# A change to a kernel

A Trainium2 kernel in Tile. Each change is traced through the code before it is run; then its result is given, and at the end why.

## The inputs

From the reference program:

~~~python
D_MODEL = 1024
BATCH = 1
SEQ = 1024
DEPTH = 1
N_MIXERS = 2
MLSTM_HEADS = 4
MLSTM_DQK = D_MODEL // (2 * MLSTM_HEADS)
MLSTM_DV = D_MODEL // MLSTM_HEADS
MLSTM_QK = MLSTM_HEADS * MLSTM_DQK
MLSTM_V = MLSTM_HEADS * MLSTM_DV
MLSTM_IN = 2 * MLSTM_QK + 2 * MLSTM_V + 2 * MLSTM_HEADS
CHUNK = 64
SCONV_WIDTH = D_MODEL
CONV_K = 3
D_FF = 2816
EPS = 1e-6
kernel_name = "xlstm_shortconv_convffn_hybrid"
_drawn_inputs = setup_inputs
def setup_inputs(seed: int = 0) -> dict:
    key = jax.random.key(seed)
    ks = jax.random.split(key, 24)
    f32 = jnp.float32
    def nrm(k, shape, scale):
        return jax.random.normal(k, shape, f32) * scale
    def gain(k, shape):
        return 1.0 + 0.02 * jax.random.normal(k, shape, f32)
    b_i = 0.1 * jax.random.normal(ks[3], (MLSTM_HEADS,), f32)
    b_f = 3.0 + 0.5 * jax.random.normal(ks[4], (MLSTM_HEADS,), f32)
    return {
        "x": jax.random.normal(ks[0], (BATCH, SEQ, D_MODEL), f32),
        "l0_norm_mix": gain(ks[1], (D_MODEL,)),
        "l0_mlstm_w_in": nrm(ks[2], (D_MODEL, MLSTM_IN), D_MODEL ** -0.5),
        "l0_mlstm_b_gates": jnp.concatenate([b_i, b_f]),
        "l0_mlstm_head_norm": gain(ks[5], (MLSTM_HEADS, MLSTM_DV)),
        "l0_mlstm_w_out": nrm(ks[6], (MLSTM_V, D_MODEL), MLSTM_V ** -0.5),
        "l0_norm_ffn": gain(ks[7], (D_MODEL,)),
        "l0_ffn_w_up": nrm(ks[8], (D_MODEL, 2 * D_FF), D_MODEL ** -0.5),
        "l0_ffn_conv_w": nrm(ks[9], (CONV_K, 2 * D_FF), CONV_K ** -0.5),
        "l0_ffn_conv_b": nrm(ks[10], (2 * D_FF,), 0.02),
        "l0_ffn_w_down": nrm(ks[11], (D_FF, D_MODEL), D_FF ** -0.5),
        "l1_norm_mix": gain(ks[12], (D_MODEL,)),
        "l1_sconv_w_in": nrm(ks[13], (D_MODEL, 3 * SCONV_WIDTH), D_MODEL ** -0.5),
        "l1_sconv_conv_w": nrm(ks[14], (CONV_K, SCONV_WIDTH), CONV_K ** -0.5),
        "l1_sconv_conv_b": nrm(ks[15], (SCONV_WIDTH,), 0.02),
        "l1_sconv_w_out": nrm(ks[16], (SCONV_WIDTH, D_MODEL), SCONV_WIDTH ** -0.5),
        "l1_norm_ffn": gain(ks[17], (D_MODEL,)),
        "l1_ffn_w_up": nrm(ks[18], (D_MODEL, 2 * D_FF), D_MODEL ** -0.5),
        "l1_ffn_conv_w": nrm(ks[19], (CONV_K, 2 * D_FF), CONV_K ** -0.5),
        "l1_ffn_conv_b": nrm(ks[20], (2 * D_FF,), 0.02),
        "l1_ffn_w_down": nrm(ks[21], (D_FF, D_MODEL), D_FF ** -0.5),
        "final_norm": gain(ks[22], (D_MODEL,)),
    }
def setup_inputs(seed=0):
    import zlib
    import numpy as np
    out = dict(_drawn_inputs(seed))
    spreads = {}
    factors = {'l0_mlstm_head_norm': 5.104,
     'l0_norm_ffn': 4.199,
     'l0_ffn_conv_b': 4.31,
     'final_norm': 2.818}
    for name, (base, spread) in spreads.items():
        noise = np.random.default_rng([zlib.crc32(name.encode()), seed]).standard_normal(out[name].shape)
        drawn = base * np.exp(spread * noise) if base else spread * noise
        out[name] = __import__('jax').numpy.asarray(drawn.astype(out[name].dtype))
    for name, factor in factors.items():
        out[name] = (out[name] * factor).astype(out[name].dtype)
    return out
~~~

## The kernel

This version passes the check below. Parts that the changes do not touch are left out, as marked.

~~~python
from contextlib import ExitStack, nullcontext
import concourse.bass as bass
import concourse.tile as tile
from concourse import mybir
from concourse.masks import make_identity
from concourse._compat import with_exitstack
F32 = mybir.dt.float32
F32R = mybir.dt.float32r
BF16 = mybir.dt.bfloat16
AF = mybir.ActivationFunctionType
ALU = mybir.AluOpType
PSUM = bass.MemoryType.PSUM
DRAM = bass.MemoryType.DRAM
P = 128
T = 1024
D = 1024
H = 4
DQK = 128
DV = 256
QK = 512
VW = 1024
DFF = 2816
EPS = 1e-6
NT = T // P
NK = D // P
NF = DFF // P
C_K = QK
C_V = 2 * QK
C_O = C_V + VW
C_G = C_O + VW
X_FLIP = 4
HS_LAG = 5
HS_AHEAD = 2
def bcast(ap, n=P):
    return bass.AP(ap.tensor, ap.offset, [[0, n]] + [list(d) for d in ap.ap])
# ... lines 36 to 52 left out
):
# ... lines 54 to 58 left out
    w_up_v = w_up.rearrange("(a p k) n -> p a k n", a=2, p=P)
    w_down_v = w_down.rearrange("(k p) n -> p k n", p=P)
    const = ctx.enter_context(tc.tile_pool(name="const", bufs=1))
    small = ctx.enter_context(tc.tile_pool(name="small", bufs=2))
    big = ctx.enter_context(tc.tile_pool(name="big", bufs=6))
    rawp = ctx.enter_context(tc.tile_pool(name="rawp", bufs=3))
    wp = ctx.enter_context(tc.tile_pool(name="wp", bufs=5))
    a4 = ctx.enter_context(tc.tile_pool(name="a4", bufs=4))
    gp = ctx.enter_context(tc.tile_pool(name="gp", bufs=1))
    dram = ctx.enter_context(tc.tile_pool(name="dram", bufs=1, space=DRAM))
    d2_cm = tc.tile_pool(name="d2", bufs=17)
    d2 = d2_cm.__enter__()
    ident = const.tile([P, P], F32, name="ident")
    make_identity(nc, ident)
    one = const.tile([1, P], F32, name="one")
    nc.vector.memset(one, 1.0)
    mhalf = const.tile([P, 2], F32, name="mhalf")
    nc.vector.memset(mhalf, -0.5)
    maskub = const.tile([P, P], F32, name="maskub")
# ... lines 78 to 81 left out
    )
    def after(i):
        return tc.issue_after(i.ins) if i is not None else nullcontext()
    full = slice(None)
    dma_mark = [None]
    dma_last = [None]
    def split(src_aps, shape, behind=None, raw=None):
        if raw is None:
            raw = rawp.tile([P, 1056], F32, name="raw", tag="raw")
        hi = wp.tile([P, 1056], F32R, name="whi", tag="wh")
        lo = wp.tile([P, 1056], F32R, name="wlo", tag="wl")
        n = shape[0] * shape[1]
        view = lambda t: t[:, :n].rearrange("p (a b) -> p a b", b=shape[1])
        rv, hv, lv = view(raw), view(hi), view(lo)
# ... lines 96 to 104 left out
        return hv, lv
    def mm3(ps, a, b, first, last, chain=False):
        nc.tensor.matmul(ps, a[0], b[1], start=first, stop=False, skip_group_check=chain)
        nc.tensor.matmul(ps, a[0], b[0], start=False, stop=False, skip_group_check=chain)
        return nc.tensor.matmul(ps, a[1], b[0], start=False, stop=last, skip_group_check=chain)
    def rstd_of(ss, n, width, name):
        r = small.tile([P, n], F32, name=name)
        nc.gpsimd.tensor_scalar(
            out=r, in0=ss, scalar1=1.0 / width, scalar2=EPS, op0=ALU.mult, op1=ALU.add
        )
        nc.gpsimd.tensor_tensor(r, r, mhalf[:, :n], op=ALU.pow)
        return r
    def transposed(src, dst, cols, kbase, nblk, pool, tag, bufs, step=1):
        ps = pool.tile([P, 512], F32, name="tp", tag=tag, bufs=bufs)
        for i in range(nblk):
            blk = src[:, i * P:(i + 1) * P] if step == 1 else src.rearrange("t (p k) -> t k p", k=step)[:, i]
            nc.tensor.transpose(ps[:, i * P:(i + 1) * P], blk, ident)
        psv = ps.rearrange("p (a b) -> p a b", b=P)
        hd = dst[0][:, kbase:kbase + nblk, cols]
        ih = nc.scalar.copy(hd, psv)
        return ih, nc.vector.tensor_sub(dst[1][:, kbase:kbase + nblk, cols], psv, hd.bitcast(F32))
    def flip_out(a, src, buf):
        nc.sync.dma_start(
            out=bass.AP(buf.tensor, buf.offset + a * P, [[2 * P, P], [2 * P * P, 4], [1, P]]), in_=src
        )
    def flip_in(buf, dst, cols_, r, f, behind=(None, None)):
        nc.sync.dma_start(out=r, in_=buf)
        with after(behind[1]):
            nc.vector.transpose(
                f.rearrange("p (k j b) -> p b k j", k=NK, b=4),
                r.rearrange("p (b a i k) -> p (b a) k i", b=4, a=2, k=4),
            )
        fv = f.rearrange("p (k t) -> p k t", k=NK)
        hd = dst[0][:, :, cols_]
        with after(behind[0]):
            nc.scalar.copy(hd, fv)
        return nc.vector.tensor_sub(dst[1][:, :, cols_], fv, hd.bitcast(F32))
    def big_pair(name):
        return (
            big.tile([P, NK, 512], F32R, name=name + "h", tag="t16"),
            big.tile([P, NK, 512], F32R, name=name + "l", tag="t16"),
        )
    psa_cm = tc.tile_pool(name="psa", bufs=2, space=PSUM, reuse_waits="tile")
    psa = psa_cm.__enter__()
    bg = const.tile([P, 2 * H], F32, name="bg")
    sq_mark = [None]
    def rms_scale(halves, name, behind=None):
        junk = const.tile([P, 512], BF16, name="junk", tag="junk")
        ss2 = small.tile([P, 2], F32, name="ss2")
        with after(behind):
            for n in range(2):
                sq = nc.scalar.activation(junk, halves[n], AF.Square, scale=1.0 / 32.0, accum_out=ss2[:, n:n + 1])
        sq_mark[0] = sq
        r = small.tile([P, 1], F32, name=name)
        nc.gpsimd.tensor_scalar(
            out=r, in0=ss2[:, 0:1], scalar1=ss2[:, 1:2], scalar2=EPS, op0=ALU.add, op1=ALU.add
        )
        nc.gpsimd.tensor_tensor(r, r, mhalf[:, :1], op=ALU.pow)
        return r
    def norm_rows(t, xt, behind):
        hv = [xt[:, n * 512:(n + 1) * 512] for n in range(2)]
        r = rms_scale(hv, "rstd1", behind)
        for n in range(2):
            last = nc.vector.scalar_tensor_tensor(
                out=hv[n], in0=hv[n], scalar=r, in1=g_ps[n], op0=ALU.mult, op1=ALU.mult
            )
        return last
    yT = [big_pair("yT0"), big_pair("yT1")]
    def load_x(t):
        xt = a4.tile([P, D], F32, name="xt", tag="a4")
        with after(dma_mark[0]):
            nc.sync.dma_start(out=xt, in_=x2[t * P:(t + 1) * P])
        return xt
    grow = a4.tile([1, D], F32, name="grow", tag="a4")
    nc.sync.dma_start(out=grow, in_=norm_mix.rearrange("(a b) -> a b", a=1))
    x0 = a4.tile([P, D], F32, name="xt", tag="a4")
# ... lines 181 to 183 left out
    warm = psa.tile([P, 512], F32, name="warm", tag="pc", bufs=4)
# ... lines 185 to 187 left out
    with after(wi):
        for n in range(2):
            gt = psa.tile([P, 512], F32, name="g_ps", tag="pc", bufs=4)
            nc.tensor.matmul(gt, one, grow[:, n * 512:(n + 1) * 512], start=True, stop=True)
            g_ps.append(gt)
    gn = const.tile([P, NT, 2 * H], F32, name="gn")
    v_aug = {}
    def v_tile(p, t):
        vt = d2.tile([P, 2, 258], F32, name="vt", tag="d2")
        nc.vector.memset(vt[:, :, 256:258], 1.0)
        v_aug[p, t] = vt
        return vt
    x_d = [dram.tile([P, D], F32, name=f"x_d{t}") for t in range(NT)]
    xf = []
    def prep(t, behind=None):
# ... lines 203 to 205 left out
        if t >= X_FLIP:
            for a in range(2):
                flip_out(a, xt[:, a * 512:(a + 1) * 512], x_d[t][:, :])
            if not xf:
                xf.append(big.tile([P, 4, D], F32, name="xf", tag="t16"))
# ... lines 211 to 215 left out
    def ystat(t, k):
        half, cols = t // 4, slice((t % 4) * P, (t % 4 + 1) * P)
        return yT[half][0][:, k, cols], yT[half][1][:, k, cols]
    def v0(t):
        pa = psa.tile([P, 264], F32, name="pv0", tag="pa")
        pb = psa.tile([P, 256], F32, name="pv1", tag="pb")
        for ps, w in ((pa, wv0[0]), (pb, wv0[1])):
            for k in range(NK):
                mm3(ps, ystat(t, k), (w[k // 4][0][:, k % 4], w[k // 4][1][:, k % 4]), k == 0, k == NK - 1)
        vt = v_tile(0, t)
        nc.vector.tensor_copy(vt[:, 0, :256], pa[:, :256])
        nc.vector.tensor_add(gn[:, t, :], pa[:, 256:264], bg)
        nc.vector.tensor_copy(vt[:, 1, :256], pb)
# ... lines 229 to 238 left out
    raw_b = [big.tile([P, 1024], F32, name=f"raw_b{kq}", tag="t16") for kq in range(2)]
# ... lines 240 to 252 left out
    gate_cm = tc.tile_pool(name="gate", side="right", bufs=1)
    gate = gate_cm.__enter__()
    z = gate.tile([P, NT, H], F32, name="zabs")
    lf = gate.tile([P, NT, H], F32, name="lf")
    li = gate.tile([P, NT, H], F32, name="li")
# ... lines 258 to 262 left out
    R = NT * H
# ... lines 264 to 267 left out
    def v1(t):
        pa = psa.tile([P, 512], F32, name="pv2", tag="pa" if t % 2 else "pb")
        for k in range(NK):
            w = wv1[k // 2]
            mm3(pa, ystat(t, k), (w[0][:, k % 2], w[1][:, k % 2]), k == 0, k == NK - 1)
        vt = v_tile(1, t)
        nc.scalar.copy(vt[:, :, :256], pa.rearrange("p (a b) -> p a b", a=2))
    v1(0)
    gps = psa.tile([P, 512], F32, name="gps", tag="pc", bufs=4)
    nc.tensor.transpose(gps[:R, 0:P], li.rearrange("p a b -> p (a b)"), ident)
    nc.tensor.transpose(gps[:R, P:2 * P], lf.rearrange("p a b -> p (a b)"), ident)
    rows = gate.tile([R, 2, P], F32, name="rows")
    nc.vector.tensor_copy(rows.rearrange("p a b -> p (a b)"), gps[:R, :2 * P])
    ones_r = gate.tile([R, P], F32, name="ones_r")
    nc.vector.memset(ones_r, 1.0)
    ab = gate.tile([R, 3, P], F32, name="ab")
# ... lines 284 to 286 left out
    ends = gate.tile([R, 2], F32, name="ends")
# ... lines 288 to 290 left out
    gps2 = psa.tile([P, 512], F32, name="gps2", tag="pc", bufs=4)
    nc.tensor.transpose(gps2[:1, 0:R], ends[:, 0:1], ident[:R, :R])
    nc.tensor.transpose(gps2[:1, R:2 * R], ends[:, 1:2], ident[:R, :R])
    er = gate.tile([1, 2, H, NT], F32, name="er")
    nc.vector.tensor_copy(er, gps2[:1, :2 * R].rearrange("p (a c h) -> p a h c", a=2, h=H))
    mch = gate.tile([1, H, NT + 1], F32, name="mch")
# ... lines 297 to 301 left out
    mrow = gate.tile([1, NT, H], F32, name="mrow")
    nc.vector.tensor_copy(mrow, mch[:, :, :NT].rearrange("p h c -> p c h"))
    v1(2)
    gps3 = psa.tile([P, 512], F32, name="gps3", tag="pc", bufs=4)
    nc.tensor.matmul(gps3[:R, 0:1], mrow.rearrange("p c h -> p (c h)"), one[:, 0:1], start=True, stop=True)
    mprev = gate.tile([R, 1], F32, name="mprev")
    nc.vector.tensor_copy(mprev, gps3[:R, 0:1])
    mt = gate.tile([R, P], F32, name="mt")
    nc.vector.scalar_tensor_tensor(out=mt, in0=ab[:, 2], scalar=mprev, in1=ab[:, 0], op0=ALU.max, op1=ALU.add)
    bc = gate.tile([R, 2, P], F32, name="bc")
    nc.vector.tensor_sub(bc[:, 0], ab[:, 0], mt)
    nc.scalar.activation(bc[:, 1], bc[:, 0], AF.Exp, bias=mprev)
    ea = gate.tile([R, P], F32, name="ea")
    nc.scalar.activation(ea, mt, AF.Exp, scale=-1.0)
    v1(3)
    gps4 = psa.tile([P, 512], F32, name="gps4", tag="pc", bufs=4)
    nc.tensor.transpose(gps4[:, 0:R], ab[:, 1], ident[:R, :R])
    nc.tensor.transpose(gps4[:, R:2 * R], ea, ident[:R, :R])
    cols = const.tile([P, 2, NT, H], F32, name="cols")
    nc.vector.tensor_copy(cols.rearrange("p a c h -> p (a c h)"), gps4[:, :2 * R])
    scr = [dram.tile([R, P], F32, name=f"scr{i}") for i in range(2)]
    nc.sync.dma_start(out=scr[0], in_=bc[:, 0])
    nc.sync.dma_start(out=scr[1], in_=bc[:, 1])
    def rows_bcast(i, c, h0, nh):
        s = scr[i][c * H + h0:c * H + h0 + nh, :]
        return bass.AP(s.tensor, s.offset, [[0, P], [P, nh], [1, P]])
    decay = {}
    def decay_quad(p, q):
        dt_ = a4.tile([P, 4, 2, P], F32, name="dmat", tag="a4")
        s = scr[0][4 * q * H + 2 * p:4 * q * H + 2 * p + 1, :]
        nc.sync.dma_start(out=dt_, in_=bass.AP(s.tensor, s.offset, [[0, P], [H * P, 4], [1, 2 * P]]))
        for i in range(4):
            for j in range(2):
                nc.vector.scalar_tensor_tensor(
                    out=dt_[:, i, j], in0=dt_[:, i, j], scalar=cols[:, 0, 4 * q + i, 2 * p + j:2 * p + j + 1],
                    in1=maskub, op0=ALU.add, op1=ALU.add,
                )
        dv = dt_.rearrange("p i j t -> p (i j t)")
# ... lines 340 to 342 left out
    cwr = a4.tile([NF * 2, 4, P], F32, name="cwr", tag="a4")
    nc.sync.dma_start(out=cwr[:, :3], in_=conv_w.rearrange("t (m c) -> m t c", c=P))
    nc.sync.dma_start(out=cwr[:, 3], in_=conv_b.rearrange("(m c) -> m c", c=P))
    cwp = psa.tile([P, 4, 2 * NF], F32, name="cwp", tag="pc", bufs=4)
    for i in range(4):
        nc.tensor.transpose(cwp[:, i], cwr[:, i], ident[:2 * NF, :2 * NF])
    cw = const.tile([P, 4, 2 * NF], F32, name="cw")
    nc.vector.tensor_copy(cw, cwp)
# ... lines 351 to 354 left out
    qT = big.tile([P, H, T], F32, name="qT", tag="t16")
    kT = big.tile([P, H, T], F32, name="kT", tag="t16")
    def stat_w(src, col, behind=None):
        cs = slice(col, col + P)
        return split([(slice(4 * a, 4 * a + 4), full, src[:, a, :, cs]) for a in range(2)], (NK, P), behind)
    for h in range(H):
        for isq in (True, False):
            w = stat_w(w_in_v, h * DQK + (0 if isq else C_K))
            ps = [psa.tile([P, 512], F32, name="pqk", tag=tg) for tg in ("pa", "pb")]
            for half in range(2):
                for k in range(NK):
                    mm3(ps[half], (w[0][:, k], w[1][:, k]), (yT[half][0][:, k], yT[half][1][:, k]), k == 0, k == NK - 1)
            for half in range(2):
                sl = slice(half * 512, half * 512 + 512)
                if isq:
                    nc.scalar.mul(qT[:, h, sl], ps[half], float(DQK) ** -0.5)
                else:
                    nc.vector.tensor_copy(kT[:, h, sl], ps[half])
    hn = gp.tile([P, H * DV], F32, name="hn", tag="g")
    with after(dma_mark[0]):
        nc.sync.dma_start(out=hn, in_=bcast(head_norm.rearrange("h d -> (h d)")))
    dma_mark[0] = None
    gate_cm.__exit__(None, None, None)
    mix_cm = tc.tile_pool(name="mix", side="right", bufs=2, reuse_waits="tile")
    mix = mix_cm.__enter__()
    hs_t = {}
    wo = {}
    def o_weights(p):
        wo[p] = [
            split([(full, slice(0, 512), w_in_v[:, kp // 2, kp % 2 * 2:kp % 2 * 2 + 2, C_O + 512 * p:C_O + 512 * p + 512])], (2, 512))
            for kp in range(4)
        ]
    def o_gate(p, c):
        ps = psa.tile([P, 512], F32, name="po", tag="pa")
        for k in range(NK):
            w = wo[p][k // 2]
            mark = mm3(ps, ystat(c, k), (w[0][:, k % 2], w[1][:, k % 2]), k == 0, k == NK - 1)
        hs = d2.tile([P, 516], F32, name="hs", tag="d2")
        nc.scalar.activation(hs[:, :512], ps, AF.Sigmoid)
        nc.gpsimd.tensor_tensor(hs[:, :512], hs[:, :512], hn[:, p * 512:(p + 1) * 512], op=ALU.mult)
        hs_t[p, c] = hs
        return mark
    c32 = mix.tile([P, 2, 258], F32, name="c32", bufs=1)
    state = [None]
    hs_mark = []
    def hi_lo(dst, src):
        nc.scalar.copy(dst[0], src)
        nc.vector.tensor_sub(dst[1], src, dst[0].bitcast(F32))
    def front(p, c):
        cs = slice(c * P, (c + 1) * P)
        h0 = 2 * p
        dm = decay.pop((p, c))
        more = c + 1 < NT
        nsk = 2 if more else 1
        sk = psa.tile([P, 2, 2, P], F32, name="sk", tag="pb")
        for j in range(2):
            nc.tensor.matmul(sk[:, 0, j], kT[:, h0 + j, cs], qT[:, h0 + j, cs], start=True, stop=True)
        if more:
            for j in range(2):
                nc.tensor.transpose(sk[:, 1, j], kT[:, h0 + j, cs], ident)
        dec = qs = None
        v = a4.tile([P, 2, 2, 258], F32R, name="vhl", tag="a4")
# ... lines 417 to 420 left out
        skx = mix.tile([P, 2, 2, 2, P], F32R, name="skx", bufs=1)
        hi_lo((skx[:, 0, :nsk], skx[:, 1, :nsk]), sk[:, :nsk])
        if c:
            scb = mix.tile([P, 2, P], F32, name="scb")
            nc.sync.dma_start(out=scb, in_=rows_bcast(1, c, h0, 2))
            dec = small.tile([P, 2, 1], F32, name="dec")
            nc.vector.tensor_copy(dec, scb[:, :, P - 1:P])
            nc.vector.tensor_mul(scb, qT[:, h0:h0 + 2, cs], scb)
            qs = mix.tile([P, 2, 2, P], F32R, name="qs", bufs=1)
            hi_lo((qs[:, 0], qs[:, 1]), scb)
        return skx, qs, v, dec
    def back(p, c, skx, qs, v, dec):
# ... lines 433 to 435 left out
        if more:
            for j in range(2):
                kv = psa.tile([P, 258], F32, name="kv", tag="pc", bufs=4)
                mm3(kv, (skx[:, 0, 1, j], skx[:, 1, 1, j]), (v[:, 0, j], v[:, 1, j]), True, True)
                if c == 0:
                    nc.vector.tensor_copy(c32[:, j], kv)
                else:
                    nc.vector.scalar_tensor_tensor(
                        out=c32[:, j], in0=c32[:, j], scalar=dec[:, j], in1=kv, op0=ALU.mult, op1=ALU.add
                    )
        den = small.tile([P, 2], F32, name="den")
        nums = []
        for j in range(2):
            num = psa.tile([P, 258], F32, name="num", tag="pc", bufs=4)
            mm3(num, (skx[:, 0, 0, j], skx[:, 1, 0, j]), (v[:, 0, j], v[:, 1, j]), True, c == 0)
            if c:
                mm3(num, (qs[:, 0, j], qs[:, 1, j]), (prev[:, 0, j], prev[:, 1, j]), False, True)
            nums.append(num)
        if more:
            state[0] = mix.tile([P, 2, 2, 258], F32R, name="cst", bufs=1)
            hi_lo((state[0][:, 0], state[0][:, 1]), c32)
        ss = small.tile([P, 2], F32, name="ssh")
        junk = const.tile([P, 512], BF16, name="junk2", tag="junk")
        for j in range(2):
            ej = cols_e[:, c, h0 + j:h0 + j + 1]
            nc.vector.scalar_tensor_tensor(
                out=den[:, j:j + 1], in0=nums[j][:, 256:257], scalar=-1.0, in1=ej, op0=ALU.mult, op1=ALU.max
            )
            nc.vector.tensor_max(den[:, j:j + 1], nums[j][:, 256:257], den[:, j:j + 1])
        rden = small.tile([P, 2], F32, name="rden")
        nc.vector.reciprocal(rden, den)
        for j in range(2):
            nc.scalar.activation(
                junk[:, :256], nums[j][:, :256], AF.Square, scale=rden[:, j:j + 1], accum_out=ss[:, j:j + 1]
            )
        r = rstd_of(ss, 2, DV, "rstdh")
        f = small.tile([P, 2], F32, name="fh")
        nc.vector.tensor_mul(f, rden, r)
        hs = hs_t[p, c]
        for j in range(2):
            sl = slice(j * 256, j * 256 + 256)
            mark = nc.vector.scalar_tensor_tensor(
                out=hs[:, sl], in0=nums[j][:, :256], scalar=f[:, j:j + 1], in1=hs[:, sl], op0=ALU.mult, op1=ALU.mult
            )
        hs_mark.append(mark)
# ... lines 481 to 484 left out
    def out_weights(n, behind=None):
        return [
            split([(full, slice(0, 512), w_out_v[:, kp // 2, kp % 2 * 2:kp % 2 * 2 + 2, 512 * n:512 * n + 512])], (2, 512), behind if kp == 1 else None)
            for kp in range(4)
        ]
    add_mark = [None]
    def out_proj(n, t, w):
        half, cols_ = t // 4, slice((t % 4) * P, (t % 4 + 1) * P)
        xt = d2.tile([P, 516], F32, name="x1", tag="d2")
        nc.sync.dma_start(out=xt[:, :512], in_=x2[t * P:(t + 1) * P, n * 512:(n + 1) * 512])
        ps = psa.tile([P, 512], F32, name="pout", tag="pa")
        for k in range(NK):
            mark = mm3(ps, (hsT[half][0][:, k, cols_], hsT[half][1][:, k, cols_]),
                (w[k // 2][0][:, k % 2], w[k // 2][1][:, k % 2]), k == 0, k == NK - 1)
        add_mark[0] = nc.vector.tensor_add(xt[:, :512], xt[:, :512], ps)
        x1[n, t] = xt
        return mark
    hs_d = [dram.tile([P, D], F32, name=f"hs_d{t}") for t in range(NT)]
    y_d = [dram.tile([P, D], F32, name=f"y_d{t}") for t in range(NT)]
    def hs_tr(t, pool, tag):
        if t % 4 == 0:
            hsT[t // 4] = big_pair(f"hsT{t // 4}")
        cols_ = slice((t % 4) * P, (t % 4 + 1) * P)
        flip_in(
            hs_d[t][:, :], hsT[t // 4], cols_, pool.tile([P, D], F32, name="flip_r", tag=tag),
            a4.tile([P, D], F32, name="flip_f", tag="a4"),
        )
    steps = [(p, c) for p in range(2) for c in range(NT)]
    o_weights(0)
    o_gate(0, 0)
    for i, (p, c) in enumerate(steps):
        parts = front(p, c)
        if i + 1 < len(steps):
            if steps[i + 1] == (1, 0):
                o_weights(1)
            mark = o_gate(*steps[i + 1])
        else:
            w = out_weights(0, (None, hs_mark[-2]))
            mark = out_proj(0, 0, w)
        with after(mark):
            back(p, c, *parts)
        if (p, c) in ((0, 3), (0, 4)):
            decay_quad(1, c - 3)
        if p and c >= HS_LAG:
            hs_tr(c - HS_LAG, a4, "a4")
    mix_cm.__exit__(None, None, None)
    flip_cm = tc.tile_pool(name="flip", side="right", bufs=3, reuse_waits="tile")
    flip = flip_cm.__enter__()
    g_ffn = gp.tile([P, D], F32, name="g_ffn", tag="g")
    nc.sync.dma_start(out=g_ffn, in_=bcast(norm_ffn))
    for t in range(1, NT):
        if t == 1:
            for t2 in range(NT - HS_LAG, HS_AHEAD + 1):
                hs_tr(t2, flip, "r")
        if HS_AHEAD < t + HS_AHEAD < NT:
            hs_tr(t + HS_AHEAD, flip, "r")
        out_proj(0, t, w)
    w = out_weights(1)
    NQ = 4
    HF = NF // 2
    x1_d = [dram.tile([P, D], F32, name=f"x1_d{t}") for t in range(NT)]
    h_d = [dram.tile([P, 7 * 512], F32, name=f"h_d{k}") for k in range(HF)]
    yc = {}
    half_t = {}
    b21 = {}
    def combo(name):
        yc[name] = big.tile([P, 2, NQ, 512], F32R, name="yc_" + name, tag="t16")
    def put(name, t, src, behind=None):
        cols_ = slice((t % 4) * P, (t % 4 + 1) * P)
        hd = yc[name][:, 0, :, cols_]
        sv = src.rearrange("p (k t) -> p k t", k=NQ)
        with after(behind):
            nc.scalar.copy(hd, sv)
        return nc.vector.tensor_sub(yc[name][:, 1, :, cols_], sv, hd.bitcast(F32))
    def ffn_norm(t):
        y = a4.tile([P, D], F32, name="y2", tag="a4")
        r = rms_scale([x1[n, t][:, :512] for n in range(2)], "rstd3")
        for n in range(2):
            sl = slice(n * 512, n * 512 + 512)
            nc.vector.scalar_tensor_tensor(
                out=y[:, sl], in0=x1[n, t][:, :512], scalar=r, in1=g_ffn[:, sl], op0=ALU.mult, op1=ALU.mult
            )
            if t < NT - 1:
                flip_out(n, y[:, sl], y_d[t][:, :])
            nc.sync.dma_start(out=x1_d[t][:, sl], in_=x1[n, t][:, :512])
        return y
    def halves(t):
        lo_k = d2.tile([P, 516], F32, name="f0", tag="d2")[:, :512]
        if t < 4:
            if t % 2 == 0:
                b21[t // 2] = a4.tile([P, 2, 512], F32, name="b21", tag="a4")
            hi_k = b21[t // 2][:, t % 2]
        else:
            hi_k = d2.tile([P, 516], F32, name="f1", tag="d2")[:, :512]
        half_t[t] = [lo_k, hi_k]
        return half_t[t]
    def flip_halves(t):
        r = flip.tile([P, D], F32, name="flip_r", tag="r")
        nc.sync.dma_start(out=r, in_=y_d[t][:, :])
        rv = r.rearrange("p (b a i k) -> p a b k i", b=4, a=2, k=4)
        for a, dst in enumerate(halves(t)):
            nc.vector.transpose(dst.rearrange("p (k j b) -> p b k j", k=4, b=4), rv[:, a])
    def turn_halves(t, y):
        for a, dst in enumerate(halves(t)):
            ps = psa.tile([P, 512], F32, name="tp", tag="pc", bufs=4)
            yv = y[:, a * 512:(a + 1) * 512].rearrange("t (p k) -> t k p", k=4)
            for i in range(4):
                nc.tensor.transpose(ps[:, i * P:(i + 1) * P], yv[:, i], ident)
            nc.scalar.copy(dst, ps)
    def mix_a(t):
        f = half_t[t]
        if t < 4:
            if t == 0:
                combo("b11")
                combo("b21")
            put("b11", t, f[0])
            put("b21", t, f[1])
            return
        if t == 4:
            combo("b22")
            combo("t1")
        g = half_t[t - 4]
        nc.vector.tensor_sub(g[0], f[0], g[0])
        put("t1", t, g[0])
        nc.vector.tensor_sub(g[0], f[1], g[0])
        nc.vector.tensor_sub(f[0], f[1], f[0])
        nc.vector.tensor_sub(g[1], g[1], g[0])
        put("b22", t, f[1])
    ys = {}
    for t in range(NT):
        out_proj(1, t, w)
        ys[t] = ffn_norm(t)
        if t >= 2:
            flip_halves(t - 2)
            mix_a(t - 2)
    flip_halves(NT - 2)
    mix_a(NT - 2)
    flip_cm.__exit__(None, None, None)
    sp_cm = tc.tile_pool(name="sp", side="right", bufs=1, reuse_waits="tile")
    sp = sp_cm.__enter__()
    def prep_load(j):
        rg, rv = [rawp.tile([P, 1056], F32, name="raw", tag="raw") for _ in range(2)]
        for r, m in ((rg, j), (rv, NF + j)):
            v = r[:, :1024].rearrange("p (k c) -> p k c", c=P)
            for a in range(2):
                nc.sync.dma_start(out=v[:, a * NQ:(a + 1) * NQ], in_=w_up_v[:, a, :, m * P:(m + 1) * P])
        return rg[:, :1024], rv[:, :1024]
    def pieces(src):
        n = src.shape[1]
        hi = wp.tile([P, 1056], F32R, name="whi", tag="wh")
        lo = wp.tile([P, 1056], F32R, name="wlo", tag="wl")
        nc.scalar.copy(hi[:, :n], src)
        nc.vector.tensor_sub(lo[:, :n], src, hi[:, :n].bitcast(F32))
        return [(hi[:, i * 512:(i + 1) * 512], lo[:, i * 512:(i + 1) * 512]) for i in range(n // 512)]
    def prep_first(j):
        rg, rv = prep_load(j)
        a11, a12 = pieces(rg)
        return rg, rv, a11, a12
    def prep_rest(rg, rv, a11, a12):
        s23 = sp.tile([P, 1024], F32, name="s23")
        s4 = sp.tile([P, 512], F32, name="s4")
        g0, g1, v0_, v1_ = rg[:, :512], rg[:, 512:], rv[:, :512], rv[:, 512:]
        nc.vector.tensor_sub(s23[:, 512:], g0, v0_)
        nc.vector.tensor_add(v0_, v0_, v1_)
        s1, a22 = pieces(rv)
        nc.vector.tensor_sub(s23[:, :512], v0_, g0)
        nc.vector.tensor_sub(s4, g1, s23[:, :512])
        s2, s3 = pieces(s23)
        s4 = pieces(s4)[0]
        return {1: (a11, "b11"), 2: (a12, "b21"), 3: (s4, "b22"), 4: (a22, "t4"), 5: (s1, "t1"), 6: (s2, "t2"), 7: (s3, "t3")}
    def product(ps, w, name, first):
        yv = yc[name]
        for k in range(NQ):
            ks = slice(k * P, (k + 1) * P)
            mm3(ps, (w[0][:, ks], w[1][:, ks]), (yv[:, 0, k], yv[:, 1, k]), first and k == 0, k == NQ - 1, True)
    def early(w):
        x = psa.tile([P, 512], F32, name="px", tag="pb")
        product(x, w[2], "b11", True)
        y = psa.tile([P, 512], F32, name="py", tag="pc", bufs=4)
        product(y, w[3], "b21", True)
        return x, y
    first = {}
    for j in (0, HF):
        first[j] = prep_first(j)
    bank = {j: early(first[j]) for j in first}
    turn_halves(NT - 1, ys[NT - 1])
    mix_a(NT - 1)
    ready = {0: prep_rest(*first[0])}
    for name, src in (("t2", 0), ("t3", 1)):
        combo(name)
        for t in range(4):
            put(name, t, half_t[t + 4 * src][0])
    d2_cm.__exit__(None, None, None)
    late_cm = tc.tile_pool(name="late", bufs=1, reuse_waits="tile")
    late = late_cm.__enter__()
    yc["t4"] = late.tile([P, 2, NQ, 512], F32R, name="yc_t4")
    for t in range(4):
        put("t4", t, half_t[t][1])
    def up(j, ops, banks):
        ug = late.tile([P, 1028], F32, name="ug", tag="ug", bufs=2)
        uv = late.tile([P, 1028], F32, name="uv", tag="uv", bufs=2)
        for u in (ug, uv):
            nc.gpsimd.memset(u[:, :2], 0.0)
        g0, g1, v0_, v1_ = ug[:, 2:514], ug[:, 514:1026], uv[:, 2:514], uv[:, 514:1026]
        if banks is None:
            x = psa.tile([P, 512], F32, name="px", tag="pb")
            product(x, *ops[1], True)
        else:
            x, y = banks
        nc.scalar.copy(g0, x)
        z = psa.tile([P, 512], F32, name="pz", tag="pa")
        product(z, *ops[5], True)
        nc.scalar.copy(v1_, z)
        product(x, *ops[6], False)
        nc.scalar.copy(g1, x)
        if banks is None:
            y = psa.tile([P, 512], F32, name="py", tag="pc", bufs=4)
            product(y, *ops[2], True)
        nc.vector.tensor_add(g0, g0, y)
        product(x, *ops[7], False)
        nc.vector.tensor_add(v1_, v1_, x)
        product(z, *ops[3], False)
        nc.vector.tensor_add(g1, g1, z)
        product(x, *ops[4], False)
        nc.scalar.copy(v0_, x)
        return ug, uv
    def act(j, us):
        accs = []
        for m, u in zip((j, NF + j), us):
            acc = a4.tile([P, T], F32, name="acc", tag="a4")
            nc.scalar.activation(acc, u[:, 2:1026], AF.Identity, bias=cw[:, 3, m:m + 1], scale=cw[:, 2, m:m + 1])
            for d, tap in ((1, 1), (2, 0)):
                nc.vector.scalar_tensor_tensor(
                    out=acc, in0=u[:, 2 - d:1026 - d], scalar=cw[:, tap, m:m + 1], in1=acc, op0=ALU.mult, op1=ALU.add
                )
            accs.append(acc)
        ga, va = accs
        nc.scalar.activation(ga, ga, AF.Silu)
        nc.vector.tensor_mul(va, ga, va)
        return va
    def h_pair(k, h0, h1):
        hx = sp.tile([P, 3, 512], F32, name="hx")
        a11, a21, a12, a22 = h0[:, :512], h0[:, 512:], h1[:, :512], h1[:, 512:]
        nc.vector.tensor_sub(hx[:, 1], a11, a21)
        nc.vector.tensor_add(a21, a21, a22)
        nc.sync.dma_start(out=h_d[k][:, 2 * 512:4 * 512], in_=h1)
        nc.sync.dma_start(out=h_d[k][:, :2 * 512], in_=h0)
        nc.vector.tensor_sub(hx[:, 0], a21, a11)
        nc.vector.tensor_sub(hx[:, 2], a12, hx[:, 0])
        nc.sync.dma_start(out=h_d[k][:, 4 * 512:], in_=hx.rearrange("p a b -> p (a b)"))
    order = [j for k in range(HF) for j in (k, HF + k)]
    hold = None
    for i, j in enumerate(order):
        us = up(j, ready.pop(j), bank.pop(j, None))
        if i + 1 < len(order):
            nj = order[i + 1]
            ready[nj] = prep_rest(*(first.pop(nj) if nj in first else prep_first(nj)))
        h = act(j, us)
        if j < HF:
            hold = h
        else:
            h_pair(j - HF, hold, h)
    late_cm.__exit__(None, None, None)
    tb_cm = tc.tile_pool(name="tb", bufs=1, reuse_waits="tile")
    tb = tb_cm.__enter__()
    g_fin = gp.tile([P, D], F32, name="g_fin", tag="g")
    nc.sync.dma_start(out=g_fin, in_=bcast(final_norm))
    keep = [big.tile([P, 4, D], F32, name=f"keep{i}", tag="t16") for i in range(3)]
    xr = [big.tile([P, 4, D], F32, name=f"xr{i}", tag="t16") for i in range(2)]
    tw = [tb.tile([P, 512], F32, name=f"tw{k}") for k in range(HF)]
    def load_x1():
        for t in range(NT):
            nc.sync.dma_start(out=xr[t // 4][:, t % 4], in_=x1_d[t][:, :])
    def x1v(t, n):
        return xr[t // 4][:, t % 4, n * 512:(n + 1) * 512]
    A_COL = {1: 0, 5: 1, 2: 2, 4: 3, 6: 4, 7: 5, 3: 6}
    N0, N1 = slice(0, 512), slice(512, D)
    def operands(q, k):
        raw = rawp.tile([P, 1056], F32, name="raw", tag="raw")
        a, b = raw[:, :512], raw[:, 512:1024]
        c = A_COL[q] * 512
        nc.sync.dma_start(out=a, in_=h_d[k][:, c:c + 512])
        b11, b22 = keep[k // 4][:, k % 4, :512], keep[k // 4][:, k % 4, 512:]
        src = b
        if q == 1:
            nc.sync.dma_start(out=b11, in_=w_down_v[:, k, N0])
            src = b11
        elif q == 5:
            nc.sync.dma_start(out=b, in_=w_down_v[:, k, N1])
            src = tw[k]
            nc.vector.tensor_sub(src, b, b11)
        elif q == 6:
            nc.sync.dma_start(out=b22, in_=w_down_v[:, HF + k, N1])
            src = tw[k]
            nc.vector.tensor_sub(src, b22, src)
        elif q == 3:
            src = b22
        elif q == 7:
            nc.sync.dma_start(out=b, in_=w_down_v[:, k, N1])
            nc.vector.tensor_sub(b, b22, b)
        else:
            nc.sync.dma_start(out=b, in_=w_down_v[:, HF + k, N0])
            if q == 4:
                nc.vector.tensor_sub(b, b, tw[k])
        if src is b:
            return pieces(raw[:, :1024])
        hi = wp.tile([P, 1056], F32R, name="whi", tag="wh")
        lo = wp.tile([P, 1056], F32R, name="wlo", tag="wl")
        for i, v in enumerate((a, src)):
            sl = slice(i * 512, i * 512 + 512)
            nc.scalar.copy(hi[:, sl], v)
            nc.vector.tensor_sub(lo[:, sl], v, hi[:, sl].bitcast(F32))
        return [(hi[:, i * 512:(i + 1) * 512], lo[:, i * 512:(i + 1) * 512]) for i in range(2)]
    def block(ps, ab, i, first, last):
        (ah, al), b = ab
        ts_ = slice(i * P, (i + 1) * P)
        mm3(ps, (ah[:, ts_], al[:, ts_]), b, first, last, True)
    fin = {}
    def final_a(t, add):
        xv = [x1v(t, n) for n in range(2)]
        y = a4.tile([P, D], F32, name="yo", tag="a4")
        eng = nc.vector if t == NT - 1 else nc.gpsimd
        eng.tensor_tensor(y[:, :512], xv[0], g_fin[:, :512], op=ALU.mult)
        fin[t] = (y, rms_scale(xv, "rstdf"))
    def final_b(t):
        y, r = fin[t]
        o = out2[t * P:(t + 1) * P]
        nc.scalar.activation(y[:, :512], y[:, :512], AF.Copy, scale=r)
        nc.scalar.dma_start(out=o[:, :512], in_=y[:, :512])
        nc.vector.scalar_tensor_tensor(
            out=y[:, 512:], in0=x1v(t, 1), scalar=r, in1=g_fin[:, 512:], op0=ALU.mult, op1=ALU.mult
        )
        nc.sync.dma_start(out=o[:, 512:], in_=y[:, 512:])
    def four(tags):
        return [psa.tile([P, 512], F32, name="pd", tag=tg, bufs=4 if tg == "pc" else 2) for tg in tags]
    X = four(("pc",) * 4)
    plan = ((1, "x", True, 0, 0), (5, "z", True, 4, 1), (6, "x", False, 0, 1), (3, "z", False, 0, 1),
            (7, "x", False, 4, 1), (2, "y", True, 0, 0), (4, "x", False, 4, 0))
    LAST = 4
    for q, which, new, t0, n in plan:
        if which == "x":
            ps = X
        elif new:
            ps = ZY = four(("pa", "pa", "pb", "pb"))
        else:
            ps = ZY
        tail = []
        for k in range(HF):
            ab = operands(q, k)
            if q == 4 and k >= HF - LAST:
                tail.append(ab)
                continue
            for i in range(4):
                block(ps[i], ab, i, new and k == 0, k == HF - 1)
            if q == 1 and k == 0:
                load_x1()
            if q == 4 and 0 < k <= 4:
                final_a(k - 1, None)
                final_b(k - 1)
        for i in range(4):
            for m, ab in enumerate(tail):
                block(ps[i], ab, i, False, m == LAST - 1)
            xv = x1v(t0 + i, n)
            add = nc.vector.tensor_add(xv, xv, ps[i])
            if q == 4:
                final_a(t0 + i, add)
                if i:
                    with after(add):
                        final_b(t0 + i - 1)
    final_b(NT - 1)
    tb_cm.__exit__(None, None, None)
    sp_cm.__exit__(None, None, None)
    psa_cm.__exit__(None, None, None)
_INS = [
    'x', 'l0_norm_mix', 'l0_mlstm_w_in', 'l0_mlstm_b_gates', 'l0_mlstm_head_norm', 'l0_mlstm_w_out',
    'l0_norm_ffn', 'l0_ffn_w_up', 'l0_ffn_conv_w', 'l0_ffn_conv_b', 'l0_ffn_w_down', 'final_norm',
]
_OUTS = [((1, 1024, 1024), 'float32')]
def kernel(**inputs):
# ... lines 864 to 870 left out
    for name in _INS:
        a = _np.ascontiguousarray(inputs[name])
        arrays[f"in_{name}_dram"] = a
        args.append(nc.dram_tensor(f"in_{name}_dram", a.shape, _mybir.dt.from_np(a.dtype), kind="ExternalInput").ap())
    for i, (shape, dtype) in enumerate(_OUTS):
        dt = _mybir.dt.from_np(_np.dtype(dtype))
        args.append(nc.dram_tensor(f"out_{i}_dram", shape, dt, kind="ExternalOutput").ap())
    with _tile.TileContext(nc) as tc:
        xlstm_convffn(tc, *args)
    r = _run(nc, [arrays], core_ids=[0])
# ... lines 881 to 883 left out
~~~

## The check

Each version is built for the chip and then run in the instruction-level simulator with its race detector on. The run must end, and the outputs must be finite and agree with the reference within bounds. A version can fail by a data race, a semaphore race, a deadlock, NaN or inf, wrong values, a read of memory that it has not written, or a refusal by the build. The simulator fills memory that was never written with NaN and refuses most reads of bytes that still belong to an earlier tile. Tile gives a tile its slot at its first write; tiles of one tag take their slots in the order in which the code first writes them, while other ready work may be reordered; a deadlock over slots is found when the kernel is built.

## Change 1, to the kernel above

~~~diff
--- before.py
+++ after.py
@@ -528,7 +528,9 @@
         if p and c >= HS_LAG:
             hs_tr(c - HS_LAG, a4, "a4")
     mix_cm.__exit__(None, None, None)
-    flip_cm = tc.tile_pool(name="flip", side="right", bufs=3, reuse_waits="tile")
+    ugp_cm = tc.tile_pool(name="ugp", side="right", bufs=1, reuse_waits="tile")
+    ugp = ugp_cm.__enter__()
+    flip_cm = tc.tile_pool(name="flip", side="right", bufs=2, reuse_waits="tile")
     flip = flip_cm.__enter__()
     g_ffn = gp.tile([P, D], F32, name="g_ffn", tag="g")
     nc.sync.dma_start(out=g_ffn, in_=bcast(norm_ffn))
@@ -564,71 +566,64 @@
             nc.vector.scalar_tensor_tensor(
                 out=y[:, sl], in0=x1[n, t][:, :512], scalar=r, in1=g_ffn[:, sl], op0=ALU.mult, op1=ALU.mult
             )
-            if t < NT - 1:
+            if t < 4:
                 flip_out(n, y[:, sl], y_d[t][:, :])
             nc.sync.dma_start(out=x1_d[t][:, sl], in_=x1[n, t][:, :512])
         return y
-    def halves(t):
-        lo_k = d2.tile([P, 516], F32, name="f0", tag="d2")[:, :512]
-        if t < 4:
-            if t % 2 == 0:
-                b21[t // 2] = a4.tile([P, 2, 512], F32, name="b21", tag="a4")
-            hi_k = b21[t // 2][:, t % 2]
-        else:
-            hi_k = d2.tile([P, 516], F32, name="f1", tag="d2")[:, :512]
-        half_t[t] = [lo_k, hi_k]
-        return half_t[t]
     def flip_halves(t):
         r = flip.tile([P, D], F32, name="flip_r", tag="r")
         nc.sync.dma_start(out=r, in_=y_d[t][:, :])
         rv = r.rearrange("p (b a i k) -> p a b k i", b=4, a=2, k=4)
-        for a, dst in enumerate(halves(t)):
+        if t % 2 == 0:
+            b21[t // 2] = a4.tile([P, 2, 512], F32, name="b21", tag="a4")
+        f = [d2.tile([P, 516], F32, name="f0", tag="d2")[:, :512], b21[t // 2][:, t % 2]]
+        for a, dst in enumerate(f):
             nc.vector.transpose(dst.rearrange("p (k j b) -> p b k j", k=4, b=4), rv[:, a])
+        half_t[t] = f
+        if t == 0:
+            combo("b11")
+            combo("b21")
+        put("b11", t, f[0])
+        put("b21", t, f[1])
+    def turned(y, a, last):
+        ps = psa.tile([P, 512], F32, name="tp", tag="pa" if last else "pc", bufs=2 if last else 4)
+        yv = y[:, a * 512:(a + 1) * 512].rearrange("t (p k) -> t k p", k=4)
+        for i in range(4):
+            nc.tensor.transpose(ps[:, i * P:(i + 1) * P], yv[:, i], ident)
+        return ps
     def turn_halves(t, y):
-        for a, dst in enumerate(halves(t)):
-            ps = psa.tile([P, 512], F32, name="tp", tag="pc", bufs=4)
-            yv = y[:, a * 512:(a + 1) * 512].rearrange("t (p k) -> t k p", k=4)
-            for i in range(4):
-                nc.tensor.transpose(ps[:, i * P:(i + 1) * P], yv[:, i], ident)
-            nc.scalar.copy(dst, ps)
-    def mix_a(t):
-        f = half_t[t]
-        if t < 4:
-            if t == 0:
-                combo("b11")
-                combo("b21")
-            put("b11", t, f[0])
-            put("b21", t, f[1])
-            return
         if t == 4:
             combo("b22")
             combo("t1")
+        b12, b22 = [turned(y, a, t == NT - 1) for a in range(2)]
         g = half_t[t - 4]
-        nc.vector.tensor_sub(g[0], f[0], g[0])
+        f = d2.tile([P, 516], F32, name="f0", tag="d2")[:, :512]
+        half_t[t] = [f]
+        nc.vector.tensor_sub(g[0], b12, g[0])
+        nc.scalar.copy(f, b12)
         put("t1", t, g[0])
-        nc.vector.tensor_sub(g[0], f[1], g[0])
-        nc.vector.tensor_sub(f[0], f[1], f[0])
+        put("b22", t, b22)
+        nc.vector.tensor_sub(g[0], b22, g[0])
+        nc.vector.tensor_sub(f, b22, f)
         nc.vector.tensor_sub(g[1], g[1], g[0])
-        put("b22", t, f[1])
     ys = {}
     for t in range(NT):
         out_proj(1, t, w)
         ys[t] = ffn_norm(t)
-        if t >= 2:
+        if 2 <= t < 6:
             flip_halves(t - 2)
-            mix_a(t - 2)
-    flip_halves(NT - 2)
-    mix_a(NT - 2)
+        elif t >= 6:
+            turn_halves(t - 2, ys[t - 2])
+    turn_halves(NT - 2, ys[NT - 2])
     flip_cm.__exit__(None, None, None)
     sp_cm = tc.tile_pool(name="sp", side="right", bufs=1, reuse_waits="tile")
     sp = sp_cm.__enter__()
-    def prep_load(j):
-        rg, rv = [rawp.tile([P, 1056], F32, name="raw", tag="raw") for _ in range(2)]
-        for r, m in ((rg, j), (rv, NF + j)):
-            v = r[:, :1024].rearrange("p (k c) -> p k c", c=P)
-            for a in range(2):
-                nc.sync.dma_start(out=v[:, a * NQ:(a + 1) * NQ], in_=w_up_v[:, a, :, m * P:(m + 1) * P])
-        return rg[:, :1024], rv[:, :1024]
+    def prep_load(m):
+        raw = rawp.tile([P, 1056], F32, name="raw", tag="raw")
+        v = raw[:, :1024].rearrange("p (k c) -> p k c", c=P)
+        for a in range(2):
+            nc.sync.dma_start(out=v[:, a * NQ:(a + 1) * NQ], in_=w_up_v[:, a, :, m * P:(m + 1) * P])
+        return raw[:, :1024]
     def pieces(src):
         n = src.shape[1]
         hi = wp.tile([P, 1056], F32R, name="whi", tag="wh")
@@ -636,11 +631,9 @@
         nc.scalar.copy(hi[:, :n], src)
         nc.vector.tensor_sub(lo[:, :n], src, hi[:, :n].bitcast(F32))
         return [(hi[:, i * 512:(i + 1) * 512], lo[:, i * 512:(i + 1) * 512]) for i in range(n // 512)]
-    def prep_first(j):
-        rg, rv = prep_load(j)
-        a11, a12 = pieces(rg)
-        return rg, rv, a11, a12
-    def prep_rest(rg, rv, a11, a12):
+    def prep_rest(j, early_w=None):
+        rg, rv = prep_load(j), prep_load(NF + j)
+        a11, a12 = early_w or pieces(rg)
         s23 = sp.tile([P, 1024], F32, name="s23")
         s4 = sp.tile([P, 512], F32, name="s4")
         g0, g1, v0_, v1_ = rg[:, :512], rg[:, 512:], rv[:, :512], rv[:, 512:]
@@ -657,23 +650,22 @@
         for k in range(NQ):
             ks = slice(k * P, (k + 1) * P)
             mm3(ps, (w[0][:, ks], w[1][:, ks]), (yv[:, 0, k], yv[:, 1, k]), first and k == 0, k == NQ - 1, True)
-    def early(w):
-        x = psa.tile([P, 512], F32, name="px", tag="pb")
-        product(x, w[2], "b11", True)
+    def early(w, tag, bufs):
+        x = psa.tile([P, 512], F32, name="px", tag=tag, bufs=bufs)
+        product(x, w[0], "b11", True)
         y = psa.tile([P, 512], F32, name="py", tag="pc", bufs=4)
-        product(y, w[3], "b21", True)
+        product(y, w[1], "b21", True)
         return x, y
-    first = {}
-    for j in (0, HF):
-        first[j] = prep_first(j)
-    bank = {j: early(first[j]) for j in first}
+    first, bank = {}, {}
+    for j, tag, bufs in ((0, "pb", 2), (HF, "pb", 2), (1, "pc", 4)):
+        first[j] = pieces(prep_load(j))
+        bank[j] = early(first[j], tag, bufs)
     turn_halves(NT - 1, ys[NT - 1])
-    mix_a(NT - 1)
-    ready = {0: prep_rest(*first[0])}
-    for name, src in (("t2", 0), ("t3", 1)):
+    ready = {0: prep_rest(0, first.pop(0))}
+    for name, src in (("t2", 0), ("t3", 4)):
         combo(name)
         for t in range(4):
-            put(name, t, half_t[t + 4 * src][0])
+            put(name, t, half_t[t + src][0])
     d2_cm.__exit__(None, None, None)
     late_cm = tc.tile_pool(name="late", bufs=1, reuse_waits="tile")
     late = late_cm.__enter__()
@@ -681,7 +673,7 @@
     for t in range(4):
         put("t4", t, half_t[t][1])
     def up(j, ops, banks):
-        ug = late.tile([P, 1028], F32, name="ug", tag="ug", bufs=2)
+        ug = (late if j >= HF else ugp).tile([P, 1028], F32, name="ug")
         uv = late.tile([P, 1028], F32, name="uv", tag="uv", bufs=2)
         for u in (ug, uv):
             nc.gpsimd.memset(u[:, :2], 0.0)
@@ -723,7 +715,7 @@
         nc.vector.tensor_mul(va, ga, va)
         return va
     def h_pair(k, h0, h1):
-        hx = sp.tile([P, 3, 512], F32, name="hx")
+        hx = late.tile([P, 3, 512], F32, name="hx")
         a11, a21, a12, a22 = h0[:, :512], h0[:, 512:], h1[:, :512], h1[:, 512:]
         nc.vector.tensor_sub(hx[:, 1], a11, a21)
         nc.vector.tensor_add(a21, a21, a22)
@@ -738,7 +730,7 @@
         us = up(j, ready.pop(j), bank.pop(j, None))
         if i + 1 < len(order):
             nj = order[i + 1]
-            ready[nj] = prep_rest(*(first.pop(nj) if nj in first else prep_first(nj)))
+            ready[nj] = prep_rest(nj, first.pop(nj, None))
         h = act(j, us)
         if j < HF:
             hold = h
@@ -800,21 +792,33 @@
         ts_ = slice(i * P, (i + 1) * P)
         mm3(ps, (ah[:, ts_], al[:, ts_]), b, first, last, True)
     fin = {}
-    def final_a(t, add):
-        xv = [x1v(t, n) for n in range(2)]
+    finp_cm = tc.tile_pool(name="finp", bufs=1, reuse_waits="tile")
+    finp = finp_cm.__enter__()
+    fss = finp.tile([P, NT, 2], F32, name="fss")
+    def final_sq(t, n):
+        junk = const.tile([P, 512], BF16, name="junk", tag="junk")
+        nc.scalar.activation(junk, x1v(t, n), AF.Square, scale=1.0 / 32.0, accum_out=fss[:, t, n:n + 1])
+    def final_a(t):
         y = a4.tile([P, D], F32, name="yo", tag="a4")
-        eng = nc.vector if t == NT - 1 else nc.gpsimd
-        eng.tensor_tensor(y[:, :512], xv[0], g_fin[:, :512], op=ALU.mult)
-        fin[t] = (y, rms_scale(xv, "rstdf"))
+        n = 1 if t >= 4 else 0
+        nc.gpsimd.tensor_tensor(y[:, n * 512:(n + 1) * 512], x1v(t, n), g_fin[:, n * 512:(n + 1) * 512], op=ALU.mult)
+        r = small.tile([P, 1], F32, name="rstdf")
+        nc.gpsimd.tensor_scalar(
+            out=r, in0=fss[:, t, 0:1], scalar1=fss[:, t, 1:2], scalar2=EPS, op0=ALU.add, op1=ALU.add
+        )
+        nc.gpsimd.tensor_tensor(r, r, mhalf[:, :1], op=ALU.pow)
+        fin[t] = (y, r)
     def final_b(t):
         y, r = fin[t]
         o = out2[t * P:(t + 1) * P]
-        nc.scalar.activation(y[:, :512], y[:, :512], AF.Copy, scale=r)
-        nc.scalar.dma_start(out=o[:, :512], in_=y[:, :512])
+        n = 1 if t >= 4 else 0
+        a, b = slice(n * 512, n * 512 + 512), slice((1 - n) * 512, (1 - n) * 512 + 512)
+        nc.scalar.activation(y[:, a], y[:, a], AF.Copy, scale=r)
         nc.vector.scalar_tensor_tensor(
-            out=y[:, 512:], in0=x1v(t, 1), scalar=r, in1=g_fin[:, 512:], op0=ALU.mult, op1=ALU.mult
+            out=y[:, b], in0=x1v(t, 1 - n), scalar=r, in1=g_fin[:, b], op0=ALU.mult, op1=ALU.mult
         )
-        nc.sync.dma_start(out=o[:, 512:], in_=y[:, 512:])
+        nc.scalar.dma_start(out=o[:, a], in_=y[:, a])
+        (nc.sync if t == NT - 1 else nc.scalar).dma_start(out=o[:, b], in_=y[:, b])
     def four(tags):
         return [psa.tile([P, 512], F32, name="pd", tag=tg, bufs=4 if tg == "pc" else 2) for tg in tags]
     X = four(("pc",) * 4)
@@ -839,21 +843,22 @@
             if q == 1 and k == 0:
                 load_x1()
             if q == 4 and 0 < k <= 4:
-                final_a(k - 1, None)
+                final_a(k - 1)
                 final_b(k - 1)
         for i in range(4):
             for m, ab in enumerate(tail):
                 block(ps[i], ab, i, False, m == LAST - 1)
             xv = x1v(t0 + i, n)
-            add = nc.vector.tensor_add(xv, xv, ps[i])
+            nc.vector.tensor_add(xv, xv, ps[i])
+            if q in (2, 3, 7, 4):
+                final_sq(t0 + i, n)
             if q == 4:
-                final_a(t0 + i, add)
-                if i:
-                    with after(add):
-                        final_b(t0 + i - 1)
-    final_b(NT - 1)
+                final_a(t0 + i)
+                final_b(t0 + i)
+    finp_cm.__exit__(None, None, None)
     tb_cm.__exit__(None, None, None)
     sp_cm.__exit__(None, None, None)
+    ugp_cm.__exit__(None, None, None)
     psa_cm.__exit__(None, None, None)
 _INS = [
     'x', 'l0_norm_mix', 'l0_mlstm_w_in', 'l0_mlstm_b_gates', 'l0_mlstm_head_norm', 'l0_mlstm_w_out',
~~~

### Trace

1. Hunks in order.
- `ugp` (right, bufs 1) opens under `flip`, and `flip` goes from 3 to 2 slots.
- `flip_out` runs only for t<4. `halves`/`mix_a` are split: `flip_halves` serves t<4, and `turn_halves` serves t>=4 from PSUM (`pc`, or `pa` for t=7).
- `prep_load` loads one block. `prep_rest(j, early_w)` loads both blocks.
- `early` runs for j=0, 11 and 1, with j=1's `px` on `pc`.
- `ug` is split over `ugp` and `late`; `hx` moves from `sp` to `late`.
- The final norm uses `fss` in a new pool `finp`, with `final_sq`; halves are swapped for t>=4 and the output queues change.

2. Right-side space. `flip` was 3×4096 = 12288. Now `ug` is 1028×4 = 4112, padded to 4128, plus 8192, giving 12320. The earlier `mix` on that side holds c32 2080, skx 4096, scb 2048, qs 2048 and cst 4128 = 14400 in its printed tiles, beside the same `d2`; the peak is not raised. With `sp`: 4128+4096+2048 = 10272, under the former 12288.
`late`: 16384+4128+2×4128+6144 = 34912, against 17×2080 = 35360 for `d2`. `late`+`sp`+`ugp` = 45184, the same as the former 32896+12288. `finp` is 64 bytes beside `tb`'s 22528. The right-side exits are flip, sp, ugp and the left ones finp, tb; both are last-in first-out.

3. `flip` with 2 slots. `hs_tr(t+2)` writes `flip_r` by DMA, and `nc.vector.transpose` is its only reader. `flip_halves` does likewise. Each tile is freed by work that waits for no later `flip_r`, so two slots only narrow the overlap.

4. `a4` slots with y kept longer. Before, y(4..6) ended with the `flip_out` DMA; now they live until `turn_halves(t)`, two trips later. At t=6 the live tiles are b21[0], b21[1], y4 and y5, which is four of four. y6's first write (`scalar_tensor_tensor` in `ffn_norm(6)`) stands before `turn_halves(4)` in the code. Does y6 wait on something that waits on y6?
y4's last readers are eight PE transposes. They need y4, `ident` and two `pc` slots, whose earlier `num`/`kv` users are finished. None needs y6. The order promise covers first writes of one tag only, and these transposes write `pc`; they may go ahead and free y4.
The original has the same shape: `prep_first(0)` and `prep_first(HF)` take four `raw` tiles of three, and the fourth gets its slot only from the later `prep_rest(*first[0])`. y7 likewise waits for the transposes of y5, which take the other two `pc` slots. There is no cycle. Afterwards y6 and y7 are freed by `turn_halves(6)` and `(7)`, leaving two slots for `act(0)`'s two `acc` tiles even if b21 is still held.

5. `turn_halves` arithmetic. Old: g0=f0-g0, put t1, g0=f1-g0, f0=f1-f0, g1=g1-g0, put b22. New, with b12=f0 and b22=f1: `tensor_sub(g[0], b12, g[0])`, `copy(f, b12)`, put t1, put b22, g0=b22-g0, f=b22-f, g1-=g0. The values are equal. `t3` reads `half_t[t + src][0]` with src=4, which is f for t=4..7; `t4` reads `half_t[t][1]` in `a4`, which outlives `d2`.

6. Operand legality. Each `tensor_sub` has one PSUM input (b12, b22 or `sv`), within the Trainium skill's PSUM rule that a VectorE instruction may take at most one tensor from PSUM. ScalarE and VectorE both read b12's bank; could they collide? Tile serialises two engines on one bank of a tensor.

7. `t16` order. b11 and b21 are first written at t=2, then t1 and b22 at t=6, then t2 and t3. The hsT0 pair ends with `out_proj(1,3)` and the hsT1 pair with `out_proj(1,7)`. Sequence and availability are as before.

8. PSUM tags. After `turned(4..6)` on `pc`, the early banks take py0, py11, px1 and py1: all four `pc`, while px0 and px11 take both `pb`. Would `turn_halves(7)` then starve? It uses `pa`, whose `pout` tiles are freed by `tensor_add`. `up(0)` needs only z on `pa`, as banks are given; `up(11)` and `up(1)` likewise. `up(12)` takes px on `pb` (px0 freed) and py on `pc` (py0 freed). The accumulating products continue in banks nobody else holds.

9. `wp` slots. Three early pairs and then three in `prep_rest(0)` make six against five. Is the first pair still held? `up` with banks reads ops 5, 6, 7, 3 and 4, never 1 or 2, so pair 0 dies after `early(first[0])`. In steady state four pairs are live, and the following `prep_rest` stands after `up`.

10. `rawp`: the three early loads are each freed by `pieces`. `prep_rest` calls `prep_load(j), prep_load(NF + j)`, so g0 and g1 come from fresh bytes, not from a dead tile. `pieces` returns a non-empty list, so `early_w or` chooses properly; `w[0]` and `w[1]` are a11 and a12.

11. `ug`: order 0, 11, 1, 12. `up(1)` writes `ugp`'s one slot after `act(0)` has read it; `late`'s slot similarly. The two-column memset is repeated per tile. `hx` is freed by its DMA before the next pair.

12. `fss` coverage. Last adds: (0–3, n1) at q=3, (4–7, n1) at q=7, (0–3, n0) at q=2, (4–7, n0) at q=4. `if q in (2,3,7,4)` squares exactly after these, giving all 16 columns. `final_a(0..3)` runs inside q=4, after q=2 and q=3. For t>=4, n=1 is multiplied on GpSimd (complete since q=7), and n=0 goes through `scalar_tensor_tensor` after its add. `accum_out` formerly wrote a fresh `ss2` column, so unwritten `fss` is no new condition.

13. Outputs: t=0..3 at k=1..4, t=4..7 in the closing loop; slices a and b cover both halves. The removed `after(add)` edges were ordering hints, as the data dependences remain tracked.

14. Left-out lines in `prep`, `front` and `back` are not altered. The riskiest new access is y6's write into a full `a4`; it is closed by the transposes in `turned`, which need nothing from y6. No fault was found, so a pass is forecast, with slot deadlock the residual risk.

Verdict before the run: it passes the check (chance of passing: 83 in 100).

### Result

The version passed the check. It also gave the right result on a Trainium2 chip.

## Why change 1 passed

A near version deadlocked:

~~~text
DeadlockException: Deadlock detected!
Tile ug_4298 (needed by I-4300, InstMemset from kernel.py::682) is waiting for a slot of tag 'ug' (without tag= or offset=, a tile's tag is its name) of pool 'ugp' (bufs=1); all of that tag's slots are held by ug_4090.
Tile raw_3985 (needed by I-3987, InstDMACopy from kernel.py::626) is waiting for a slot of tag 'raw' (without tag= or offset=, a tile's tag is its name) of pool 'rawp' (bufs=3); all of that tag's slots are held by raw_3914, raw_3949, raw_3950.
[cut]
~~~

From that version to this one (the hunks that bear on the fault; one other is left out):

~~~diff
--- before.py
+++ after.py
@@ -586,6 +586,6 @@
         put("b11", t, f[0])
         put("b21", t, f[1])
-    def turned(y, a):
-        ps = psa.tile([P, 512], F32, name="tp", tag="pc", bufs=4)
+    def turned(y, a, last):
+        ps = psa.tile([P, 512], F32, name="tp", tag="pa" if last else "pc", bufs=2 if last else 4)
         yv = y[:, a * 512:(a + 1) * 512].rearrange("t (p k) -> t k p", k=4)
         for i in range(4):
@@ -596,5 +596,5 @@
             combo("b22")
             combo("t1")
-        b12, b22 = turned(y, 0), turned(y, 1)
+        b12, b22 = [turned(y, a, t == NT - 1) for a in range(2)]
         g = half_t[t - 4]
         f = d2.tile([P, 516], F32, name="f0", tag="d2")[:, :512]
@@ -619,11 +619,10 @@
     sp_cm = tc.tile_pool(name="sp", side="right", bufs=1, reuse_waits="tile")
     sp = sp_cm.__enter__()
-    def prep_load(j):
-        rg, rv = [rawp.tile([P, 1056], F32, name="raw", tag="raw") for _ in range(2)]
-        for r, m in ((rg, j), (rv, NF + j)):
-            v = r[:, :1024].rearrange("p (k c) -> p k c", c=P)
-            for a in range(2):
-                nc.sync.dma_start(out=v[:, a * NQ:(a + 1) * NQ], in_=w_up_v[:, a, :, m * P:(m + 1) * P])
-        return rg[:, :1024], rv[:, :1024]
+    def prep_load(m):
+        raw = rawp.tile([P, 1056], F32, name="raw", tag="raw")
+        v = raw[:, :1024].rearrange("p (k c) -> p k c", c=P)
+        for a in range(2):
+            nc.sync.dma_start(out=v[:, a * NQ:(a + 1) * NQ], in_=w_up_v[:, a, :, m * P:(m + 1) * P])
+        return raw[:, :1024]
     def pieces(src):
         n = src.shape[1]
@@ -633,9 +632,7 @@
         nc.vector.tensor_sub(lo[:, :n], src, hi[:, :n].bitcast(F32))
         return [(hi[:, i * 512:(i + 1) * 512], lo[:, i * 512:(i + 1) * 512]) for i in range(n // 512)]
-    def prep_first(j):
-        rg, rv = prep_load(j)
-        a11, a12 = pieces(rg)
-        return rg, rv, a11, a12
-    def prep_rest(rg, rv, a11, a12):
+    def prep_rest(j, early_w=None):
+        rg, rv = prep_load(j), prep_load(NF + j)
+        a11, a12 = early_w or pieces(rg)
         s23 = sp.tile([P, 1024], F32, name="s23")
         s4 = sp.tile([P, 512], F32, name="s4")
@@ -656,14 +653,14 @@
     def early(w, tag, bufs):
         x = psa.tile([P, 512], F32, name="px", tag=tag, bufs=bufs)
-        product(x, w[2], "b11", True)
+        product(x, w[0], "b11", True)
         y = psa.tile([P, 512], F32, name="py", tag="pc", bufs=4)
-        product(y, w[3], "b21", True)
+        product(y, w[1], "b21", True)
         return x, y
     first, bank = {}, {}
     for j, tag, bufs in ((0, "pb", 2), (HF, "pb", 2), (1, "pc", 4)):
-        first[j] = prep_first(j)
+        first[j] = pieces(prep_load(j))
         bank[j] = early(first[j], tag, bufs)
     turn_halves(NT - 1, ys[NT - 1])
-    ready = {0: prep_rest(*first.pop(0))}
+    ready = {0: prep_rest(0, first.pop(0))}
     for name, src in (("t2", 0), ("t3", 4)):
         combo(name)
~~~

The place most easily broken is `rawp` with three slots, once `early` runs for j=0, HF and 1. The new loop does `first[j] = pieces(prep_load(j))`: each early `raw` tile is read only by its own `pieces`, then freed.

The near version's `prep_first` loaded rg and rv for each j and kept both for `prep_rest`: six tiles against three. By the spacing of the names, raw_3914 is likely rv of j=0, raw_3949 and raw_3950 the HF pair, and raw_3985 rg of j=1. The first rg could be freed, since the subtractions in `prep_rest` need no `wp` slot. rv of j=0 is freed only after its `pieces(rv)`, which writes tag `wh`. In code order that write stands after the `pieces` of j=1, which needs raw_3985. So each waits for the other.

ug_4298 is likely `up(1)`'s, held back as a consequence. The rule is the stated one: tiles of one tag are first written in code order.

The passing kernel before had two early pairs, so only the fourth tile waited, for rg. The move of the last `turned` to `pa` also keeps it clear of four held `pc` banks; whether `pc` alone would deadlock is not run.

The trace in hindsight. One step is false in a detail: step 6 says that each `tensor_sub` has one PSUM input, but `nc.vector.tensor_sub(g[1], g[1], g[0])` and the one inside `put("t1", t, g[0])` have none; the rule asks for at most one, so its conclusion stands. Step 10 decided it: the early loads are "each freed by `pieces`", so three slots suffice; it did not set out the `wh` order that makes holding them fatal. Step 8 covered the `pa` move. Step 14 named y6 in `a4` as riskiest, whereas the near run broke on `rawp`; the pass settles the y6 doubt for the build. The space sums recount: 14400, 34912, 45184 and 35360. Step 4's four `raw` tiles against three is right for the earlier kernel. No deciding step rested on left-out lines.

To carry over. When a prefetch is extended by one more iteration, count the tiles it holds until a later stage against the pool's slots, and check whether the releasing stage must first write another tag that the blocked iteration writes earlier in the code.
